# A change to a kernel

A Trainium2 kernel in raw Bass. Each change is traced through the code before it is run; then its result is given, and at the end why.

## The inputs

From the reference program:

~~~python
D_MODEL = 1024
BATCH = 1
SEQ = 512
DEPTH = 2
DEC_BATCH = 8
DEC_SEQ = 8
PAST_LEN = 4096
PAGE_SIZE = 128
EXPAND = 2
D_MIX = EXPAND * D_MODEL
HEAD_DIM = 64
H_A = D_MIX // (2 * HEAD_DIM)
H_B = D_MIX // (2 * HEAD_DIM)
H_KV_B = 2
R_B = H_B // H_KV_B
A_PATTERNS = ((128, 1), (512, 4), (2048, 16))
A_WINDOW = 2048
CMP_BLOCK = 32
CMP_HIDDEN = 128
SLC_BLOCK = 64
SLC_TOPN = 16
SLC_QBLOCK = 64
WIN_B = 512
WIN_QBLOCK = 128
C_DK = 128
C_DV = 128
H_C = D_MIX // C_DK
C_CHUNK = 64
N_EVEN = (DEPTH + 1) // 2
N_ODD = DEPTH // 2
ALPHA = (2 * DEPTH) ** 0.25
BETA = (8 * DEPTH) ** -0.25
SCALE = HEAD_DIM ** -0.5
LN_EPS = 1e-5
RMS_EPS = 1e-6
NEG = -1e30
FORCE = 1e4
AB_SIZES = (H_A * HEAD_DIM,) * 4 + (H_B * HEAD_DIM,) + (H_KV_B * HEAD_DIM,) * 6 + (H_B * HEAD_DIM, 3 * H_B)
AB_COLS = sum(AB_SIZES)
AB_OFFSETS = tuple(int(o) for o in np.cumsum(AB_SIZES)[:-1])
AB_VALUE_SLOTS = (2, 6, 8, 10)
kernel_name = 'hybrid_dilated_nsa_hgrn2_step'
~~~

The reference program's inputs, by name, type and shape:

~~~text
x_prompt: float32 [1, 512, 1024]
x_sample: float32 [8, 8, 1024]
cache_a_k: float32 [1, 8, 2048, 16, 64]
cache_a_v: float32 [1, 8, 2048, 16, 64]
cache_b_cmp_k: float32 [1, 320, 128, 2, 64]
cache_b_cmp_v: float32 [1, 320, 128, 2, 64]
cache_b_slc_k: float32 [1, 320, 128, 2, 64]
cache_b_slc_v: float32 [1, 320, 128, 2, 64]
cache_b_win_k: float32 [1, 8, 512, 2, 64]
cache_b_win_v: float32 [1, 8, 512, 2, 64]
state_c: float32 [1, 8, 16, 128, 128]
page_table: int32 [8, 32]
w_in_ab: float32 [1, 1024, 6960]
w_out_ab: float32 [1, 2048, 1024]
cmp_pe_k: float32 [1, 32, 64]
cmp_w1_k: float32 [1, 2048, 128]
cmp_w2_k: float32 [1, 128, 64]
cmp_pe_v: float32 [1, 32, 64]
cmp_w1_v: float32 [1, 2048, 128]
cmp_w2_v: float32 [1, 128, 64]
w_in_c: float32 [1, 1024, 8192]
c_norm_g: float32 [1, 2048]
w_out_c: float32 [1, 2048, 1024]
lb_param: float32 [2, 2048]
ln_g: float32 [2, 1024]
ln_b: float32 [2, 1024]
~~~

## The kernel

This version passes the check below. Parts that the changes do not touch are left out, as marked.

~~~python
from contextlib import ExitStack
import numpy as np
import concourse.bass as bass
from concourse import mybir
ALU = mybir.AluOpType
ACT = mybir.ActivationFunctionType
AX_X = mybir.AxisListType.X
F32 = mybir.dt.float32
I32 = mybir.dt.int32
U32 = mybir.dt.uint32
P = 128
D_MODEL = 1024
KD = D_MODEL // P
SEQ = 512
NB = 8
NT = 8
TS = NB * NT
TOK = SEQ + TS
TILES = SEQ // P
HD = 64
HA = 16
HB = 16
KVB = 2
RB = HB // KVB
PAST = 4096
PAGE = 128
WIN_A = 2048
WIN_B = 512
CB = 32
NBLK = PAST // CB
PBLK = SEQ // CB
NSEL = PAST // 64 + 1
CHID = 128
# ... lines 34 to 42 left out
QA, KA, VA, GA, QB = 0, 1024, 2048, 3072, 4096
KC, VC, KS, VS, KW, VW = 5120, 5248, 5376, 5504, 5632, 5760
GB, GL, AB_COLS = 5888, 6912, 6960
class Line:
    def __init__(self, eng, sem, start=0):
        self.eng, self.sem, self.start, self.steps = eng, sem, start, 0
# ... lines 49 to 52 left out
class Space:
# ... lines 54 to 65 left out
        for sem in Space.last.sems:
            sp.sem_clear(sem)
    def sb(self, name, shape, dt=F32):
        return self.stack.enter_context(self.nc.sbuf_tensor(f"{self.tag}_{name}", shape, dt))
    def bank(self, name, shape=(P, 512)):
        return self.stack.enter_context(self.nc.psum_tensor(f"{self.tag}_{name}", list(shape), F32))
    def sem(self, name):
        self.sems.append(self.sem_stack.enter_context(self.nc.semaphore(f"{self.tag}_{name}")))
        return self.sems[-1]
    def pool_dma_sem(self, name):
        return Space.kept.enter_context(self.nc.semaphore(f"{self.tag}_{name}"))
def turn_tokens(nc, rows, xT, ident, ident_in, page_loads, page_rows, ahead):
    with Space(nc, "t0") as s:
        x = s.sb("x", [P, TILES + 1, D_MODEL])
        turned = [s.bank(f"turned{b}", (P, 4, P)) for b in range(4)]
        x_ready = [s.sem(f"x_ready{m}") for m in range(TILES + 1)]
        turn_done, copied, ident_ready, pages_ready = (s.sem(n) for n in ("turn_done", "copied", "ident_ready", "pages_ready"))
        with nc.Block() as block:
            @block.sync
            def _(sp):
                sp.dma_start(ident[:, :], ident_in).then_inc(ident_ready, 16)
                for m, r in enumerate(rows):
                    sp.dma_start(x[0:r.shape[0], m, :], r).then_inc(x_ready[m], 16)
                for to, what, sem in ahead:
                    sp.dma_start(to, what).then_inc(sem, 16)
                for to, what in page_loads:
                    sp.dma_start(to, what, allow_slow_non_contiguous=True).then_inc(pages_ready, 16)
            @block.tensor
            def _(pe):
                pe.wait_ge(ident_ready, 16)
                for m, r in enumerate(rows):
                    n = r.shape[0]
                    pe.wait_ge(x_ready[m], 16)
                    for half in range(2):
                        t = 2 * m + half
                        if t >= 4:
                            pe.wait_ge(copied, t - 3)
                        for j in range(4):
                            k = 4 * half + j
                            last = nc.tensor.transpose(turned[t % 4][:, j, 0:n], x[0:n, m, k * P:(k + 1) * P],
                                                       ident[0:n, 0:n])
                        last.then_inc(turn_done, 1)
            @block.vector
            def _(dve):
                for m, r in enumerate(rows):
                    n = r.shape[0]
                    for half in range(2):
                        t = 2 * m + half
                        dve.wait_ge(turn_done, t + 1)
                        nc.vector.tensor_copy(xT[:, 4 * half:4 * half + 4, m * P:m * P + n],
                                              turned[t % 4][:, :, 0:n]).then_inc(copied, 1)
                idx, pages, per, rest = page_rows
                dve.wait_ge(pages_ready, 16 * len(page_loads))
                nc.vector.tensor_scalar(idx[:, :], pages[:, :], float(per), rest[:, 0:1], ALU.mult, ALU.add).then_inc(copied, 1)
                dve.wait_ge(copied, 2 * len(rows) + 1)
AB_UNITS = ([("b", KC, 408, 0, 0), ("b", KC + 408, 360, 0, 1)] + [("k", KA + 512 * i, 512, 0, i) for i in range(2)]
# ... lines 122 to 124 left out
def ab_loads(w_in, unit, w):
    wv = w_in.rearrange("e (k p) c -> p (e k) c", p=P)
    kind, c0, n, which, i = unit
    if kind in "qg" and which == 1:
        return [(w[:, k, :].rearrange("p (r g d) -> p r g d", g=KVB, d=HD)[:, :, g, :],
                 wv[:, k, c0 + 512 * g + P * i:c0 + 512 * g + P * i + P].rearrange("p (r d) -> p r d", d=HD)) for k in range(KD) for g in range(KVB)]
    if kind == "b" and i == 1:
        return [(w[:, :, 0:n], wv[:, :, c0:c0 + n]), (w[:, :, n:n + 48], wv[:, :, GL:GL + 48])]
    return [(w[:, :, 0:n], wv[:, :, c0:c0 + n])]
def project_ab(nc, xT, main, main_in, w_in, z, qT, gT, kv, kv_b, sgl, cmp_weights, pe_bias, pTc, vd, zs, ident, d, moved):
# ... lines 135 to 149 left out
        kind, c0, n, which, i = AB_UNITS[u]
# ... lines 151 to 160 left out
    stored = [Space.kept.enter_context(nc.semaphore(f"pab_stored{u}")) for u in range(2)]
# ... lines 162 to 165 left out
    n_published, n_moved = sum(len(x) for x in publish.values()), len(samples)
    published = Space.kept.enter_context(nc.semaphore("pab_published"))
    with Space(nc, "pab") as s:
# ... lines 169 to 173 left out
        w1 = gT[0][:, 0:4, :].rearrange("p a (b n) -> p (a b) n", n=CHID)
# ... lines 175 to 183 left out
        cw_in, cconst_in, w1_in = s.pool_dma_sem("cw_in"), s.pool_dma_sem("cconst_in"), s.pool_dma_sem("w1_in")
# ... lines 185 to 188 left out
        other_in, slot_in = s.sem("other_in"), [s.sem(f"slot_in{u}") for u in range(2)]
# ... lines 190 to 195 left out
        with nc.Block() as block:
            @block.sync
            def _(sp):
                def load(u):
                    sem = slot_in[u % 2] if u >= N_ROWS else (main_in, other_in)[u % 2]
                    for to, what in ab_loads(w_in, AB_UNITS[u], buffer(u)[0]):
                        sp.dma_start(to, what).then_inc(sem, 16)
# ... lines 203 to 213 left out
            def _(pe):
# ... lines 215 to 281 left out
                def rows(u):
# ... lines 283 to 385 left out
            def _(dve):
# ... lines 387 to 448 left out
                for n, (to, a, b) in enumerate(((T1[:, :, :], B12, B11), (T2[:, :, :], B22, T1[:, :, :]), (T4[:, :, :], B21, T2[:, :, :]), (B12, B22, B12))):
                    nc.vector.tensor_tensor(to, a, b, ALU.subtract).then_inc(tokens, 1)
                    dve.wait_ge(tokens, n + 1)
                line(nc.vector.memset(kc_p[:, :], 0.0))
                for u in range(NU):
                    (C11, C12, C21, C22), part, scale = places(u)
                    p0, d0 = PRODUCTS * u, DVE_READS * u
                    def add(out, bank, more):
                        nc.vector.scalar_tensor_tensor(out=out, in0=part(bank), scalar=scale, in1=more, op0=ALU.mult, op1=ALU.add).then_inc(dve_read, 1)
# ... lines 458 to 476 left out
            def _(pool):
                def load_first(u):
                    wa = cmp_weights[u][1]
                    pool.dma_start(w1, wa.rearrange("e (k p) n -> p (e k) n", p=P)).then_inc(w1_in, 16)
                def sum_of(to, a, b, op):
                    nc.gpsimd.tensor_tensor(to, a, b, op).then_inc(sums, 1)
                for u in range(NU):
# ... lines 484 to 508 left out
                    for name, src, c, n in publish.get(u - 1, ()):
                        pool.wait_ge(dve_read, DVE_READS * u)
                        pool.wait_ge(act_read, ACT_READS * u)
                        to = d[name].rearrange("e b (m p) h x -> p (e b m) (h x)", p=P)
                        pool.dma_start(to, src[:, :, c:c + n]).then_inc(published, 16)
    def move_rows(pool, n):
        if n == 0:
            rows_stored(pool)
        c, width, sample, rows = samples[n]
        out = d[f"out{sample}"].rearrange("e b t h d -> (e b) t (h d)")[:, rows - NT:rows, :]
        pool.dma_start(out, z[SEQ:TOK, c:c + width].rearrange("(b t) n -> b t n", t=NT)).then_inc(moved, 16)
    def all_moved(engine):
        engine.wait_ge(moved, 16 * n_moved)
    def all_published(engine):
        engine.wait_ge(published, 16 * n_published)
# ... lines 524 to 527 left out
class Norm:
    def __init__(self, nc, s, gain, bias, layer):
        self.nc = nc
        self.r = s.sb("r", [P, D_MODEL])
# ... lines 532 to 534 left out
        self.gain = s.sb("gain", [P, D_MODEL])
        self.bias = s.sb("bias", [P, D_MODEL])
# ... lines 537 to 539 left out
    def load(self, sp):
        sp.dma_start(self.gain[:, :], self.gain_row.broadcast_to([P, D_MODEL])).then_inc(self.gain_ready, 16)
        sp.dma_start(self.bias[:, :], self.bias_row.broadcast_to([P, D_MODEL])).then_inc(self.gain_ready, 16)
# ... lines 543 to 550 left out
        line(nc.vector.bn_aggr(self.mv[0:n, :], self.stats[0:n, :, :]))
        nc.vector.tensor_scalar(self.rstd[0:n, 0:1], self.mv[0:n, 1:2], LN_EPS, None, ALU.add).then_inc(self.var_ready, 1)
        dve.wait_ge(self.std_ready, m + 1)
        line(nc.vector.reciprocal(self.rstd[0:n, 0:1], self.rstd[0:n, 1:2]))
        line(nc.vector.tensor_scalar(self.r[0:n, :], self.r[0:n, :], self.mv[0:n, 0:1], self.rstd[0:n, 0:1],
                                     ALU.subtract, ALU.mult))
        line(nc.vector.tensor_tensor(self.r[0:n, :], self.r[0:n, :], self.gain[0:n, :], ALU.mult))
# ... lines 558 to 564 stand in the diff
    LAG, RING, TURNED, BEHIND = 3, 4, 4, 5
    ORDER = (1, 3, 0, 2)
    with Space(nc, "ap") as s:
        bias = [s.sb(f"bias{u}", [P, 2, SEQ]) for u in range(2)]
        kT_a = [s.sb(f"kTa{u}", [P, SEQ]) for u in range(2)]
        kT_b = {"S": s.sb("kTs", [P, SEQ]), "W": s.sb("kTw", [P, SEQ])}
        sc = [[s.sb(f"sc{u}{h}", [P, SEQ]) for h in range(2)] for u in range(RING)]
        pT = [s.sb(f"pT{u}", [P, 2 * SEQ]) for u in range(TURNED)]
        nmax, den, rden = (s.sb(n, [P, RING, 2]) for n in ("nmax", "den", "rden"))
# ... lines 574 to 594 left out
        def keys_of(u):
            kind, p, grp = UNITS[u]
# ... lines 597 to 602 left out
        with nc.Block() as block:
            @block.sync
            def _(sp):
                def store(grp):
                    sp.wait_ge(o_read, grp + 1)
                    sp.dma_start(out[grp], gT[grp // 8][:, grp % 8, :]).then_inc(stored, 16)
                for grp in range(16):
                    if grp >= 2:
                        sp.wait_ge(s_read, 8 * (grp - 1 if grp - 2 < 8 else 8 + 2 * (grp - 9)))
# ... lines 612 to 617 stand in the diff
                ahead(sp)
                for grp in range(12, 16):
                    store(grp)
            @block.tensor
            def _(pe):
                def scores(i):
                    u, m, cols = job(i)
                    kind, p, grp = UNITS[u]
                    if i % TILES == 0 and u in KEYS_OF:
                        pe.wait_ge(key_ready, n_keys[u])
                    for h in range(2):
# ... lines 629 to 631 left out
                        nc.tensor.matmul(bS[i % 2][h][:, 0:cols], qT[0 if kind == "A" else 1][r, p, m * P:(m + 1) * P],
                                         keys_of(u)[r, 0:cols], start=True, stop=True).then_inc(s_done, 1)
                def turn(i):
# ... lines 635 to 640 left out
                    for h in range(2):
                        for j in range(m + 1):
                            for half in range(2):
                                r, at = slice(HD * half, HD * half + HD), (h * (m + 1) + j) * HD
                                last = nc.tensor.transpose(bT[half][:, at:at + HD], sc[i % RING][h][r, j * P:(j + 1) * P], ident[r, r])
                                if h == 1 and j == m:
                                    last.then_inc(t_done[half], 1)
                def turn_keys(u):
                    kind, p, grp = UNITS[u]
# ... lines 650 to 659 left out
                def weigh(i):
                    u, m, cols = job(i)
                    kind, p, grp = UNITS[u]
# ... lines 663 to 665 left out
                    if i % TILES == 0:
                        if kind != "W" and grp >= 2:
                            pe.wait_ge(o_read, grp - 1)
# ... lines 669 to 692 left out
            def _(act):
                for i in STEPS:
# ... lines 695 to 701 left out
                    if 0 <= i < NJ:
                        u, m, cols = job(i)
                        for h in range(2):
                            act.wait_ge(s_read, 2 * i + h + 1)
                            at = sc[i % RING][h][:, 0:cols]
                            nc.scalar.activation(at, at, ACT.Exp, bias=nmax[:, i % RING, h:h + 1], scale=-1.0,
                                                 accum_out=den[:, i % RING, h:h + 1]).then_inc(exp_done, 1)
# ... lines 709 to 717 left out
            def _(dve):
                for i in STEPS:
                    if 0 <= i < NJ:
                        u, m, cols = job(i)
                        kind, p, grp = UNITS[u]
                        if i % TILES == 0 and kind != "W":
                            dve.wait_ge(bias_in[grp % 2], 16 * (grp // 2) + 16)
                        for h in range(2):
                            dve.wait_ge(s_done, 2 * i + h + 1)
                            if i >= RING and h == 0:
                                dve.wait_ge(t_done[0], place[i - RING] + 1)
                                dve.wait_ge(t_done[1], i - RING + 1)
                            nc.vector.tensor_tensor_reduce(out=sc[i % RING][h][:, 0:cols], in0=bS[i % 2][h][:, 0:cols],
                                                           in1=bias[grp % 2][:, h, SEQ - cols:SEQ], scale=-1.0, scalar=3e38,
                                                           op0=ALU.add, op1=ALU.min,
                                                           accum_out=nmax[:, i % RING, h:h + 1]).then_inc(s_read, 1)
                    if 0 <= i - 1 < NJ:
                        dve.wait_ge(exp_done, 2 * i)
                        if i - 1 >= RING:
                            dve.wait_ge(p_ready, 2 * (i - 1 - RING) + 2)
# ... lines 738 to 745 left out
                    if 0 <= i - BEHIND - 1 < NJ and (i - BEHIND - 1) % TILES == TILES - 1:
                        u = (i - BEHIND - 1) // TILES
                        kind, p, grp = UNITS[u]
# ... lines 749 to 754 left out
            def _(pool):
                for i in range(NJ):
                    u, m, cols = job(i)
                    kind, p, grp = UNITS[u]
# ... lines 759 to 770 left out
def merge_ahead(h, w_rows, ahead):
    return ([(ahead[:, k * D_MODEL:(k + 1) * D_MODEL], w_rows[k * P:(k + 1) * P, :]) for k in range(MERGE_W)]
            + [(ahead[:, MERGE_W * D_MODEL + k * SEQ:MERGE_W * D_MODEL + (k + 1) * SEQ], h[k]) for k in range(MERGE_H)])
MERGE_W, MERGE_H = 3, 2
def merge(nc, h, z, o_a, o_cmp, o_slc, o_win, x_prompt, x_sample, w_out, ln_g, ln_b, x1, x1T, ident, arena, ahead_in, rows_stored, loads, next_weights, kept_rows, kept_in):
    n, rows = TS, slice(SEQ, TOK)
    with Space(nc, "mab") as s:
        ahead = arena[0]
# ... lines 779 to 781 left out
        hT = [ahead[:, MERGE_W * D_MODEL + k * SEQ:MERGE_W * D_MODEL + (k + 1) * SEQ] if k < MERGE_H else hT_rest[:, k - MERGE_H, :] for k in range(16)]
        ins, gl = s.sb("ins", [n, 6, D_MODEL]), s.sb("gl", [n, 3, HB])
        sig, sgl = s.sb("sig", [n, 2, D_MODEL]), s.sb("sgl", [n, 3, HB])
# ... lines 785 to 795 left out
        with nc.Block() as block:
# ... lines 797 to 829 left out
            def _(act):
                act.wait_ge(in_ready, 16 * 7)
                nc.scalar.activation(sig[:, :, :], ins[:, 0:2, :], ACT.Sigmoid).then_inc(sig_ready, 1)
                nc.scalar.activation(sgl[:, :, :], gl[:, :, :], ACT.Sigmoid).then_inc(sig_ready, 1)
# ... lines 834 to 884 left out
            def _(pe):
# ... lines 886 to 908 left out
                for k in range(16):
# ... lines 910 to 913 left out
                    if k >= 12:
# ... lines 915 to 920 left out
                        for j in range(4):
                            c = (4 * (b % 2) + j) * P
                            last = nc.tensor.transpose(bank[:, j, 0:n], ins[:, 2 - b // 2, c:c + P], ident[0:n, 0:n])
# ... lines 924 to 939 left out
class Count:
    def __init__(self, start=0):
        self.start, self.n = start, 0
    def next(self):
        self.n += 1
        return self.start + self.n
# ... lines 946 to 961 stand in the diff
        kT = [s.sb(f"kT{u}", [P, NP, 2 * P]) for u in range(3)]
        sc = [s.sb(f"sc{u}", [P, KEYS]) for u in range(2)]
        pT, pT_new = s.sb("pT", [P, NK, P]), s.sb("pT_new", [NT, P])
        bias, own = s.sb("bias", [P, KEYS]), s.sb("own", [P, 4, HD])
        nmax3, nmax, den, rden = s.sb("nmax3", [P, 3]), s.sb("nmax", [P, 1]), s.sb("den", [P, 1]), s.sb("rden", [P, 1])
        wide = s.sb("wide", [P, 4, HD])
# ... lines 968 to 974 stand in the diff
            s.sem(n) for n in ("bias_ready", "zeroed", "scored", "s_read", "max_ready", "exp_done"))
        den_ready, weighed, o_read, wide_ready, on_ready = (s.sem(n) for n in ("den_ready", "weighed", "o_read", "wide_ready", "on_ready"))
        parts = [(0, n) for n in range(NF)]
# ... lines 978 to 983 stand in the diff
                both(engine, turned, key_fill(b, n, 1) + 1)
            else:
                engine.wait_ge(weighed, NF * b + n - NF + 1)
        def last_read(engine, slot):
            for i in (slot, slot + 1):
                freed(engine, max(at for at in range(len(parts)) if at % RING == i))
# ... lines 990 to 996 left out
        with nc.Block() as block:
            @block.sync
            def _(sp):
                def load(at):
                    b, n = parts[at]
                    slot, f = ring[at % RING], n % NF
                    big, last = (kc, kl) if n < NF else (vc, vl)
                    if at == NF:
                        both(sp, turned, 1)
                    if at >= RING:
                        freed(sp, at - RING)
                    if f < 4:
                        sp.dma_start(slot[:, :, :], big[b, :, 2 * f:2 * f + 2, :]).then_inc(slot_in[at % RING], 16)
                    else:
                        sp.dma_start(slot[:, :, :].rearrange("p r c -> p (r c)"), last[b, 96:128, 1, :, :]).then_inc(slot_in[at % RING], 16)
                def store(b):
                    sp.wait_ge(on_ready, b + 1)
# ... lines 1014 to 1022 stand in the diff
                    if b < NB:
                        if b >= 2:
                            sp.wait_ge(weighed, NF * (b - 1))
                        sp.dma_start(v_new[b % 2][:, :], z[SEQ + b * NT:SEQ + (b + 1) * NT, VA:VA + D_MODEL]).then_inc(new_in[b % 2], 16)
                    if b >= 4:
                        store(b - 4)
                for slot, w, arrived in next_weights:
                    last_read(sp, slot)
                    sp.dma_start(homes[slot // 2][0:HD, :].rearrange("d (c n) -> d c n", n=CHID),
                                 w.rearrange("e (c d) n -> d (e c) n", d=HD)).then_inc(arrived, 16)
                for slot, w, arrived in next_weights:
                    sp.wait_ge(arrived, 16)
                    sp.dma_start(homes[slot // 2][HD:P, :], homes[slot // 2][0:HD, :]).then_inc(arrived, 16)
# ... lines 1036 to 1038 left out
            def _(pool):
                for slot, rows, arrived in next_rows:
                    last_read(pool, slot)
                    pool.indirect_dma_start(homes[slot // 2], None, rows.rearrange("e n (s c) g d -> (e n s) (c g d)", c=CB),
                                            bass.IndirectOffsetOnAxis(ap=idx[:, 0:1], axis=0)).then_inc(arrived, 16)
            @block.tensor
            def _(pe):
# ... lines 1046 to 1049 left out
                def keys(b, f):
                    at = place[b, f]
                    pe.wait_ge(slot_in[at % RING], 16 * (at // RING) + 16)
# ... lines 1053 to 1061 left out
                def scores(b, f):
# ... lines 1063 to 1065 left out
                    for half in range(2):
                        for c in range(4):
                            j, rows = 2 * c + half, slice(QUAD * c, QUAD * (c + 1))
                            last = nc.tensor.matmul(bS[f // 2][rows, 2 * P * (f % 2):2 * P * (f % 2 + 1)], q_own[:, b, j, :],
                                                    kT[(NF * b + f) % 3][:, j, :], start=(half == 0), stop=(half == 1))
                    if f == NF - 1:
                        for half in range(2):
                            for c in range(4):
                                j, rows = 2 * c + half, slice(QUAD * c, QUAD * (c + 1))
# ... lines 1075 to 1077 left out
                def turn_weights(b):
                    pe.wait_ge(exp_done, b + 1)
                    for i in range(2):
# ... lines 1081 to 1087 left out
                        if i == 1:
                            for half in range(2):
                                r = slice(HD * half, HD * half + HD)
                                nc.tensor.transpose(pair[half][0:NT, 2 * HD:3 * HD], sc[b % 2][r, NK * P:KEYS], ident[r, r]).then_inc(turned[half], 1)
                def weigh(b):
# ... lines 1093 to 1096 left out
                    for c in range(4):
                        rows, cols = slice(QUAD * c, QUAD * (c + 1)), slice(4 * HD * c, 4 * HD * (c + 1))
                        nc.tensor.matmul(bO[rows, 0:4 * HD], pT_new[:, rows], v_new[b % 2][:, cols], start=True, stop=False)
                    for f in range(NF):
                        at = place[b, NF + f]
                        pe.wait_ge(slot_in[at % RING], 16 * (at // RING) + 16)
                        for t in range(2):
                            for c in range(4):
                                rows, cols = slice(QUAD * c, QUAD * (c + 1)), slice(4 * HD * c, 4 * HD * (c + 1))
# ... lines 1106 to 1108 left out
                pe.wait_ge(new_in_ring, 32)
# ... lines 1110 to 1125 left out
            def copy_key(eng, copy, half, b, f):
                for i in range(2):
                    n = key_fill(b, f, i)
                    eng.wait_ge(turned[half], n + 1)
                    if NF * b + f >= 3:
                        eng.wait_ge(scored, NF * b + f - 2)
                    to = kT[(NF * b + f) % 3][:, 4 * i:4 * i + 4, :].rearrange("p j (t h k) -> p j t h k", t=2, h=2)[:, :, :, half, :]
                    copy(to, bT[n % 2][half][:, :].rearrange("p (j t k) -> p j t k", j=4, t=2)).then_inc(copied[half], 1)
            def copy_weights(eng, copy, half, b):
                r = slice(HD * half, HD * half + HD)
                for i in range(2):
                    n = weight_fill(b, i)
                    eng.wait_ge(turned[half], n + 1)
                    if b >= 1:
                        eng.wait_ge(weighed, NF * b)
# ... lines 1141 to 1160 left out
            def _(dve):
# ... lines 1162 to 1182 left out
                for half in range(2):
                    for hh in range(2):
                        r, at = slice(HD * hh, HD * hh + HD), 2 * NT * half + NT * hh
                        to = q_own[r, :, :, at:at + NT].rearrange("p b (c s) t -> p b c s t", s=2)[:, :, :, half, :]
# ... lines 1187 to 1212 left out
def compress_sample(nc, z, pools, idx, weights, pe_bias, x, x_in, kc, vc, next_rows, first, first_in, qd, kT_new, loads, ident, w1, w1_in, x_first_in):
    NU, FILLS, EACH = 2 * NB, 4, 8
    pool_rows = [p.rearrange("e n (s c) g d -> (e n s) (c g d)", c=CB) for p in pools]
    with Space(nc, "cmp") as s:
        q = s.sb("q", [TS, RB, KVB, HD])
        k_old = s.sb("k_old", [TS, 2, P])
        xT = [s.sb(f"xT{u}", [P, CB, P]) for u in range(2)]
# ... lines 1220 to 1227 left out
        with nc.Block() as block:
# ... lines 1229 to 1257 left out
            def _(pe):
                def fill(i, f):
# ... lines 1260 to 1265 left out
                    rows = first[0] if i == 1 else x[u]
# ... lines 1267 to 1343 left out
            def _(dve):
# ... lines 1345 to 1354 left out
                def queries():
                    dve.wait_ge(setup, 1)
                    dve.wait_ge(zeroed, 1)
                    for g in range(KVB):
                        rows = slice(g * HD, (g + 1) * HD)
# ... lines 1360 to 1373 left out
def attend_sample_b(nc, z, pools, idx, win_k, win_v, first, first_in, second, kc, vc, qd, kT_new, consts, const_ready, o_cmp, o_slc, o_win, ident, ahead):
# ... lines 1375 to 1379 left out
    with Space(nc, "sb") as s:
        xk, xv = ([x, y] for x, y in zip(first, second))
        xwk, xwv = ([s.sb(f"{n}{u}", [P, 4, P]) for u in range(2)] for n in ("xwk", "xwv"))
        v_new = [s.sb(f"v_new{u}", [NT, 2, P]) for u in range(2)]
# ... lines 1384 to 1429 left out
        with nc.Block() as block:
            @block.sync
            def _(sp):
                def load(b):
                    u = b % 2
                    if b >= 2:
                        sp.wait_ge(o_done, b - 1)
                    sp.dma_start(xwk[u][:, :, :], wk[b]).then_inc(w_in[u], 16)
                    sp.dma_start(xwv[u][:, :, :], wv[b]).then_inc(w_in[u], 16)
                    for j, c in enumerate((VS, VW)):
                        sp.dma_start(v_new[u][:, j, :], z[SEQ + b * NT:SEQ + (b + 1) * NT, c:c + P]).then_inc(w_in[u], 16)
# ... lines 1441 to 1790 left out
def first_head(w_in, ahead):
    wv = w_in.rearrange("e (k p) (s c) -> p (e k) s c", p=P, s=4)
    to = ahead[:, :].rearrange("p (s k c) -> p s k c", s=4, k=KD)
    return [(to[:, at], wv[:, :, c, 0:P]) for c, at in enumerate((1, 2, 0, 3))]
def recurrence(nc, xT, w_in, consts, const_ready, state0, state_p, state_s, oT, ident, moves, arena, ahead_in, next_weights, next_rows, next_in, bR, spare, spare_free):
# ... lines 1796 to 1799 left out
    with Space(nc, "rec") as s:
# ... lines 1801 to 1830 left out
        rows = [s.sb(f"rows{u}", [P, 2 * P]) for u in range(2)]
# ... lines 1832 to 1837 left out
        stored, moved = s.pool_dma_sem("stored"), s.pool_dma_sem("moved")
# ... lines 1839 to 2379 left out
    def all_stored(sp):
        sp.wait_ge(stored, 32 * HC)
        sp.wait_ge(moved, 16 * 4 * NB)
# ... lines 2383 to 2467 left out
SCRATCH = {"z": (TOK, AB_COLS), "h": (16, P, SEQ), "x1": (TILES, P, D_MODEL)}
for _n in ("oA", "ocmp", "oslc", "owin"):
    SCRATCH[_n] = (TOK, D_MODEL)
def old_rows(d):
    pairs = []
    for src, dst, rows in ((d["cache_a_k"], d["out4"], WIN_A), (d["cache_a_v"], d["out5"], WIN_A),
                           (d["cache_b_win_k"], d["out16"], WIN_B), (d["cache_b_win_v"], d["out17"], WIN_B)):
        flat = "e b r h d -> (e b) r (h d)"
        pairs.append((dst.rearrange(flat)[:, 0:rows - NT], src.rearrange(flat)[:, NT:rows]))
    return pairs
def build(nc, d):
    with ExitStack() as top:
        Space.kept, Space.last = top, None
        def keep(stack, name, shape, dt=F32):
            return stack.enter_context(nc.sbuf_tensor(name, shape, dt))
        def sem(name):
            return top.enter_context(nc.semaphore(name))
        arena = [keep(top, f"arena{i}", [P, 4 * D_MODEL]) for i in range(3)]
        ahead = arena[0]
        ident = keep(top, "ident", [P, P])
        pe_bias = [keep(top, f"pe_bias{u}", [P, 1]) for u in range(2)]
        idx, pages = (keep(top, n, [P, NB], I32) for n in ("page_idx", "pages"))
        rest = keep(top, "place_in_page", [P, 1])
        per = PAGE // CB
        page_loads = [(pages[r:P:per, :], d["page_table"].rearrange("b j -> j b")) for r in range(per)] + [(rest[:, :], d["block_of_page"])]
        xp = d["x_prompt"].rearrange("b (m p) c -> (b m) p c", p=P)
        xp2, xs2 = d["x_prompt"].rearrange("b t c -> (b t) c"), d["x_sample"].rearrange("b t c -> (b t) c")
# ... lines 2495 to 2554 stand in the diff
        x1 = keep(top, "x1", [P, TILES + 1, D_MODEL])
        x1T = keep(top, "x1T", [P, KD, TOK])
        x1_kept = [sem(f"x1_kept{u}") for u in range(2)]
        def rows_stored(sp):
            a_stored(sp)
            b_stored(sp)
        def load_consts(sp):
            for to, what in rec_consts:
                sp.dma_start(to[:, :], what).then_inc(rec_const_ready, 16)
            sp.dma_start(lbp[:, :, :], d["lb_param"].rearrange("l (h p) -> p l h", p=P), allow_slow_non_contiguous=True).then_inc(rec_const_ready, 16)
            sp.dma_start(gain[:, :], d["c_norm_g"].rearrange("e (h p) -> p (e h)", p=P), allow_slow_non_contiguous=True).then_inc(rec_const_ready, 16)
        def load_head(sp):
            for to, what in first_head(d["w_in_c"], ahead):
                sp.dma_start(to, what).then_inc(rec_in, 16)
        out_rows = [a[:, k * D_MODEL:(k + 1) * D_MODEL] for a in arena[0:2] for k in range(4)]
        def load_out(sp, first, arrived):
            for k in range(first, first + 4):
                sp.dma_start(out_rows[k], d["w_out_c"].rearrange("e r c -> (e r) c")[k * P:(k + 1) * P, :]).then_inc(arrived, 16)
        merge(nc, d["h"], d["z"], d["oA"], d["ocmp"], d["oslc"], d["owin"], xp2, xs2, d["w_out_ab"], d["ln_g"], d["ln_b"], x1, x1T, ident,
              arena, merge_in, rows_stored, load_consts, load_head, d["x1"], x1_kept)
        oT = keep(top, "oT", [P, HC, TOK])
        three = [top.enter_context(nc.psum_tensor(f"three{i}", [P, 512], F32)) for i in range(3)]
        rec_stored = recurrence(nc, x1T, d["w_in_c"], [to for to, what in rec_consts] + [lbp, gain], rec_const_ready,
                                d["state_c"].rearrange("e b h k v -> (e b) h k v"),
                                d["out18"].rearrange("e b h k v -> (e b h) k v"), d["out19"].rearrange("e b h k v -> (e b) h k v"),
                                oT, ident, old_rows(d), arena, rec_in,
                                [lambda sp: load_out(sp, 0, out_in[0]), lambda sp: load_out(sp, 4, out_in[1])], out_rows, out_in, three, [x1[:, m, :] for m in range(TILES)], x1_kept)
# ... lines 2582 to 2635 left out
    for name, shape in SCRATCH.items():
        d[name] = nc.dram_tensor(f"scratch_{name}", shape, F32, kind="Internal").ap()
    for i, shape in enumerate(OUT_SHAPES):
# ... lines 2639 to 2642 left out
~~~

## The check

Each version is built for the chip and then run in the instruction-level simulator with its race detector on. The run must end, and the outputs must be finite and agree with the reference within bounds. A version can fail by a data race, a semaphore race, a deadlock, NaN or inf, wrong values, a read of memory that it has not written, or a refusal by the build. The simulator fills memory that was never written with NaN and refuses most reads of bytes that still belong to an earlier tile. The race detector takes semaphore waits and drains, with what follows from them, as order. Queue order serves between TensorE's matmuls and transposes, except in the row-tile case below; on another engine it does not order a compute instruction's write after an earlier compute instruction's read, whatever the distance. It also counts as data races, when nothing orders them, two engines on one PSUM bank and 32-partition quadrant, reads included; two matmuls from different row tiles of one tiling mode into one bank and quadrant; and two Pool instructions in which different Q7 cores both read or both write the same 16 partitions, the cores being counted from each operand's start partition. A wait on an engine's compute instruction covers its earlier compute instructions. Most reads of SBUF or PSUM bytes last written under another tensor's name are refused, padding included.

## Change 1, to the kernel above

~~~diff
--- before.py
+++ after.py
@@ -558,7 +558,7 @@
     def scalar(self, act, m, n):
         act.wait_ge(self.var_ready, m + 1)
         self.nc.scalar.activation(self.rstd[0:n, 1:2], self.rstd[0:n, 0:1], ACT.Sqrt).then_inc(self.std_ready, 1)
-def attend_prompt(nc, qT, gT, kv, kv_b, sgl, pTc, vd, ident, bias_p, out, n_moved, move_rows, all_moved, ahead):
+def attend_prompt(nc, qT, gT, kv, kv_b, sgl, pTc, vd, ident, bias_p, out, n_moved, move_rows, all_moved, early, ahead):
     UNITS = [("A", p, p) for p in range(8)] + [(kind, r, 8 + r) for r in range(RB) for kind in "SW"]
     NU, NJ = len(UNITS), TILES * len(UNITS)
     KEYS_OF = {u for u, (kind, p, grp) in enumerate(UNITS) if kind == "A" or p == 0}
@@ -612,6 +612,8 @@
                     sp.dma_start(bias[grp % 2][:, :, :], bias_p[grp]).then_inc(bias_in[grp % 2], 16)
                     if grp == 2:
                         s.clear_last(sp)
+                    if grp == 3:
+                        early(sp)
                     if grp >= 4:
                         store(grp - 4)
                 sp.wait_ge(pv_done, TILES * 8)
@@ -946,16 +948,16 @@
 def cache_parts(cache):
     return (cache.rearrange("e b (p r) h d -> (e b) p r (h d)", r=16),
             cache.rearrange("e b (a s q r) h d -> (e b) a s q (r h d)", s=2, q=4, r=2))
-def attend_sample_a(nc, z, cache_k, cache_v, o, on, ident, consts, arena, later, ring_in, new_in_ring, idx, next_rows, next_weights):
+def attend_sample_a(nc, z, cache_k, cache_v, o, on, ident, consts, arena, late, ring_in, late_in, new_in_ring, idx, next_rows, next_weights):
     NP, NF, NK, RING = HA // 2, 5, 10, 13
     KEYS = NK * P + NT
     QUAD = 4 * NT
     (kc, kl), (vc, vl) = cache_parts(cache_k), cache_parts(cache_v)
     with Space(nc, "sa") as s:
-        homes = [a[:, :] for a in arena] + [a[:, :, :].rearrange("p c k -> p (c k)") for a in later]
+        v_new = [s.sb(f"v_new{u}", [NT, D_MODEL]) for u in range(2)]
+        homes = [a[:, :] for a in arena] + [late[:, 4 * D_MODEL * u:4 * D_MODEL * (u + 1)] for u in range(2)]
         ring = [a[:, 2 * D_MODEL * i:2 * D_MODEL * (i + 1)].rearrange("p (r k) -> p r k", r=2) for a in homes for i in range(2)]
         ring += [s.sb(f"ring{i}", [P, 2, D_MODEL]) for i in range(10, RING)]
-        v_new = [s.sb(f"v_new{u}", [NT, D_MODEL]) for u in range(2)]
         q, k_new = (ring[NF][0:TS, i, :] for i in range(2))
         q_own = s.sb("q_own", [P, NB, NP, QUAD])
         kT_new = s.sb("kT_new", [P, NP, TS])
@@ -968,7 +970,7 @@
         bT = [[s.bank(f"bT{w}{half}") for half in range(2)] for w in range(2)]
         bS = [s.bank(f"bS{i}") for i in range(3)]
         bO = s.bank("bO")
-        slot_in = ring_in + [s.sem(f"slot_in{i}") for i in range(NF, RING)]
+        slot_in = ring_in + [s.sem("slot_in5")] + late_in + [s.sem(f"slot_in{i}") for i in range(10, RING)]
         new_in, turned, copied = ([s.sem(f"{n}{u}") for u in range(2)] for n in ("new_in", "turned", "copied"))
         stored = [s.pool_dma_sem(f"stored{u}") for u in range(2)]
         bias_ready, zeroed, scored, s_read, max_ready, exp_done = (
@@ -978,6 +980,7 @@
         for b in range(1, NB + 1):
             parts += [(b, n) for n in range(NF - 1) if b < NB] + [(b - 1, NF + n) for n in range(NF)] + [(b, NF - 1) for _ in range(b < NB)]
         place = {part: at for at, part in enumerate(parts)}
+        there = [0, 1, 2, 3, 4, 6, 7, 8, 9]
         def freed(engine, at):
             b, n = parts[at]
             if n < NF:
@@ -1014,9 +1017,10 @@
                     sp.dma_start(o[SEQ + b * NT:SEQ + (b + 1) * NT, :].rearrange("t (h d) -> h t d", d=HD), on[b % 2][:, :]).then_inc(stored[b % 2], 16)
                 sp.dma_start(bias[:, :], consts["bias_a_s"]).then_inc(bias_ready, 16)
                 sp.dma_start(own[:, :, :].rearrange("p h d -> p (h d)"), consts["own_head"]).then_inc(bias_ready, 16)
+                load(10)
                 for b in range(NB + 1):
                     for at, part in enumerate(parts):
-                        if at >= NF and part in ([(b, n) for n in range(NF)] + [(b - 1, NF + n) for n in range(NF)]):
+                        if at not in there + [10] and part in ([(b, n) for n in range(NF)] + [(b - 1, NF + n) for n in range(NF)]):
                             load(at)
                     if b == 0:
                         s.clear_last(sp)
@@ -2495,60 +2499,66 @@
         x_rows = [xp[m] for m in range(TILES)] + [xs2]
         moved, w_first_in = sem("moved"), sem("w_first_in")
         cmp_weights = ((d["cmp_pe_k"], d["cmp_w1_k"], d["cmp_w2_k"]), (d["cmp_pe_v"], d["cmp_w1_v"], d["cmp_w2_v"]))
-        with ExitStack() as s:
-            hT = [keep(s, f"gT{i}", [P, 8, SEQ]) for i in range(2)]
-            kv = [a[:, :].rearrange("p (m c) -> p m c", m=TILES) for a in arena[0:2]]
-            qT = [arena[2][:, :].rearrange("p (g t) -> p g t", g=8), keep(s, "qT1", [P, 8, SEQ])]
-            kv_b = keep(s, "kv_b", [P, TILES, GB - KC + 3 * HB])
-            sgl = keep(s, "sgl", [P, TILES, 3 * HB])
-            pTc = [keep(s, f"pTc{g}", [P, SEQ]) for g in range(KVB)]
-            vd = keep(s, "vd", [P, KVB, P // PBLK, HD])
-            zs = [keep(s, f"zs{u}", [P, 256]) for u in range(2)]
-            with ExitStack() as s2:
-                xT, main = keep(s2, "xT", [P, KD, TOK]), keep(s2, "pab_w", [P, 7 * D_MODEL])
-                first_unit = [(to, what, w_first_in) for to, what in
-                              ab_loads(d["w_in_ab"], AB_UNITS[0], main[:, 0:4096].rearrange("p (k c) -> p k c", k=KD))]
-                turn_tokens(nc, x_rows, xT, ident, d["ident"], page_loads, (idx, pages, per, rest), first_unit)
-                n_moved, move_rows, all_moved, all_published, z_stored = project_ab(nc, xT, main, w_first_in, d["w_in_ab"], d["z"], qT, hT, kv, kv_b, sgl, cmp_weights, pe_bias, pTc, vd, zs,
-                                    ident, d, moved)
-            ring_in, new_in_ring = [sem(f"ring_in{i}") for i in range(5)], sem("new_in_ring")
-            def load_keys(sp):
-                all_published(sp)
-                z_stored(sp)
-                kc, kl = cache_parts(d["cache_a_k"])
-                slots = [a[:, 2 * D_MODEL * i:2 * D_MODEL * (i + 1)] for a in arena for i in range(2)]
-                for i, c in enumerate((QA, KA)):
-                    sp.dma_start(slots[5][0:TS, i * D_MODEL:(i + 1) * D_MODEL], d["z"][SEQ:TOK, c:c + D_MODEL]).then_inc(new_in_ring, 16)
-                for f in range(4):
-                    sp.dma_start(slots[f].rearrange("p (r c) -> p r c", r=2), kc[0, :, 2 * f:2 * f + 2, :]).then_inc(ring_in[f], 16)
-                sp.dma_start(slots[4], kl[0, 96:128, 1, :, :]).then_inc(ring_in[4], 16)
-            h_stored = attend_prompt(nc, qT, hT, kv, kv_b, sgl, pTc, vd, ident, d["bias_p"], d["h"], n_moved, move_rows, all_moved, load_keys)
-        w_out_ab = d["w_out_ab"].rearrange("e r c -> (e r) c")
-        merge_in, rec_in, rec_const_ready = (sem(n) for n in ("merge_ahead_in", "rec_w0_in", "rec_const_ready"))
-        out_in = [sem(f"out_ahead_in{i}") for i in range(2)]
-        with ExitStack() as s:
-            x_cmp = [arena[i][:, :].rearrange("p (c k) -> p c k", k=P) for i in (1, 0)]
-            first = [keep(s, f"first_{n}", [P, CB, P]) for n in "kv"]
-            w1 = [arena[2][:, :].rearrange("p (c n) -> p c n", n=CHID), first[1]]
-            w1_in, x_first_in = [sem(f"cmp_w1{u}_in") for u in range(2)], sem("cmp_x_first_in")
-            x_cmp_in = [sem(f"cmp_x{u}_in") for u in range(2)]
-            cmp_rows, slc_rows = (d["cache_b_cmp_k"], d["cache_b_cmp_v"]), (d["cache_b_slc_k"], d["cache_b_slc_v"])
-            on = [keep(s, f"oA_rows{u}", [P, HD]) for u in range(2)]
-            a_stored = attend_sample_a(nc, d["z"], d["cache_a_k"], d["cache_a_v"], d["oA"], on, ident, d, arena, first, ring_in, new_in_ring, idx,
-                                       ((2, cmp_rows[0], x_cmp_in[0]), (6, cmp_rows[1], x_first_in)), ((4, cmp_weights[0][1], w1_in[0]), (8, cmp_weights[1][1], w1_in[1])))
-            kc, vc = (keep(s, n, [P, NB, P]) for n in ("kc", "vc"))
-            first_in, sb_const_ready = [sem(f"first_{n}_in") for n in "kv"], sem("sb_const_ready")
-            qd, kT_new = keep(s, "qd", [P, NB, KVB, RB, NT]), keep(s, "kT_new", [P, 2, TS])
-            sb_consts = [(keep(s, f"sb_{n}", [P, d[n].shape[1]]), d[n]) for n in ("slc_base", "slc_slope", "slc_new", "bias_win_s", "group_sum")]
-            compress_sample(nc, d["z"], cmp_rows, idx, cmp_weights, pe_bias, x_cmp, x_cmp_in, kc, vc, slc_rows, first, first_in,
-                            qd, kT_new, [(to[:, :], what, sb_const_ready) for to, what in sb_consts], ident, w1, w1_in, x_first_in)
-            arena, ahead = arena[::-1], arena[2]
-            def load_merge(sp):
-                h_stored(sp)
-                for to, what in merge_ahead(d["h"], w_out_ab, ahead):
-                    sp.dma_start(to, what).then_inc(merge_in, 16)
-            b_stored = attend_sample_b(nc, d["z"], slc_rows, idx, d["cache_b_win_k"], d["cache_b_win_v"], first, first_in, x_cmp, kc, vc, qd, kT_new,
-                                       [to for to, what in sb_consts], sb_const_ready, d["ocmp"], d["oslc"], d["owin"], ident, load_merge)
+        with ExitStack() as until_merge:
+            late = keep(until_merge, "late", [P, 8 * D_MODEL])
+            first = [late[:, 4 * D_MODEL * u:4 * D_MODEL * (u + 1)].rearrange("p (c k) -> p c k", c=CB) for u in range(2)]
+            with ExitStack() as s:
+                hT = [keep(s, f"gT{i}", [P, 8, SEQ]) for i in range(2)]
+                kv = [a[:, :].rearrange("p (m c) -> p m c", m=TILES) for a in arena[0:2]]
+                qT = [arena[2][:, :].rearrange("p (g t) -> p g t", g=8), keep(s, "qT1", [P, 8, SEQ])]
+                kv_b = keep(s, "kv_b", [P, TILES, GB - KC + 3 * HB])
+                sgl = keep(s, "sgl", [P, TILES, 3 * HB])
+                pTc = [keep(s, f"pTc{g}", [P, SEQ]) for g in range(KVB)]
+                vd = keep(s, "vd", [P, KVB, P // PBLK, HD])
+                zs = [keep(s, f"zs{u}", [P, 256]) for u in range(2)]
+                with ExitStack() as s2:
+                    xT, main = keep(s2, "xT", [P, KD, TOK]), late[:, 0:7 * D_MODEL]
+                    first_unit = [(to, what, w_first_in) for to, what in
+                                  ab_loads(d["w_in_ab"], AB_UNITS[0], main[:, 0:4096].rearrange("p (k c) -> p k c", k=KD))]
+                    turn_tokens(nc, x_rows, xT, ident, d["ident"], page_loads, (idx, pages, per, rest), first_unit)
+                    n_moved, move_rows, all_moved, all_published, z_stored = project_ab(nc, xT, main, w_first_in, d["w_in_ab"], d["z"], qT, hT, kv, kv_b, sgl, cmp_weights, pe_bias, pTc, vd, zs,
+                                        ident, d, moved)
+                ring_in, late_in, new_in_ring = [sem(f"ring_in{i}") for i in range(5)], [sem(f"late_in{i}") for i in range(4)], sem("new_in_ring")
+                def load_late(sp):
+                    (kc, kl), (vc, vl) = cache_parts(d["cache_a_k"]), cache_parts(d["cache_a_v"])
+                    for i, rows in enumerate([kc[1, :, 2 * f:2 * f + 2, :] for f in (1, 2, 3)] + [vc[0, :, 0:2, :]]):
+                        sp.dma_start(late[:, 2 * D_MODEL * i:2 * D_MODEL * (i + 1)].rearrange("p (r c) -> p r c", r=2), rows).then_inc(late_in[i], 16)
+                def load_keys(sp):
+                    all_published(sp)
+                    z_stored(sp)
+                    kc, kl = cache_parts(d["cache_a_k"])
+                    slots = [a[:, 2 * D_MODEL * i:2 * D_MODEL * (i + 1)] for a in arena for i in range(2)]
+                    for i, c in enumerate((QA, KA)):
+                        sp.dma_start(slots[5][0:TS, i * D_MODEL:(i + 1) * D_MODEL], d["z"][SEQ:TOK, c:c + D_MODEL]).then_inc(new_in_ring, 16)
+                    for f in range(4):
+                        sp.dma_start(slots[f].rearrange("p (r c) -> p r c", r=2), kc[0, :, 2 * f:2 * f + 2, :]).then_inc(ring_in[f], 16)
+                    sp.dma_start(slots[4], kl[0, 96:128, 1, :, :]).then_inc(ring_in[4], 16)
+                h_stored = attend_prompt(nc, qT, hT, kv, kv_b, sgl, pTc, vd, ident, d["bias_p"], d["h"], n_moved, move_rows, all_moved, load_late, load_keys)
+            w_out_ab = d["w_out_ab"].rearrange("e r c -> (e r) c")
+            merge_in, rec_in, rec_const_ready = (sem(n) for n in ("merge_ahead_in", "rec_w0_in", "rec_const_ready"))
+            out_in = [sem(f"out_ahead_in{i}") for i in range(2)]
+            with ExitStack() as s:
+                x_cmp = [arena[i][:, :].rearrange("p (c k) -> p c k", k=P) for i in (1, 0)]
+                w1 = [arena[2][:, :].rearrange("p (c n) -> p c n", n=CHID), first[1]]
+                w1_in, x_first_in = [sem(f"cmp_w1{u}_in") for u in range(2)], sem("cmp_x_first_in")
+                x_cmp_in = [sem(f"cmp_x{u}_in") for u in range(2)]
+                cmp_rows, slc_rows = (d["cache_b_cmp_k"], d["cache_b_cmp_v"]), (d["cache_b_slc_k"], d["cache_b_slc_v"])
+                on = [keep(s, f"oA_rows{u}", [P, HD]) for u in range(2)]
+                a_stored = attend_sample_a(nc, d["z"], d["cache_a_k"], d["cache_a_v"], d["oA"], on, ident, d, arena, late, ring_in, late_in, new_in_ring, idx,
+                                           ((2, cmp_rows[0], x_cmp_in[0]), (6, cmp_rows[1], x_first_in)), ((4, cmp_weights[0][1], w1_in[0]), (8, cmp_weights[1][1], w1_in[1])))
+                kc, vc = (keep(s, n, [P, NB, P]) for n in ("kc", "vc"))
+                first_in, sb_const_ready = [sem(f"first_{n}_in") for n in "kv"], sem("sb_const_ready")
+                qd, kT_new = keep(s, "qd", [P, NB, KVB, RB, NT]), keep(s, "kT_new", [P, 2, TS])
+                sb_consts = [(keep(s, f"sb_{n}", [P, d[n].shape[1]]), d[n]) for n in ("slc_base", "slc_slope", "slc_new", "bias_win_s", "group_sum")]
+                compress_sample(nc, d["z"], cmp_rows, idx, cmp_weights, pe_bias, x_cmp, x_cmp_in, kc, vc, slc_rows, first, first_in,
+                                qd, kT_new, [(to[:, :], what, sb_const_ready) for to, what in sb_consts], ident, w1, w1_in, x_first_in)
+                arena, ahead = arena[::-1], arena[2]
+                def load_merge(sp):
+                    h_stored(sp)
+                    for to, what in merge_ahead(d["h"], w_out_ab, ahead):
+                        sp.dma_start(to, what).then_inc(merge_in, 16)
+                b_stored = attend_sample_b(nc, d["z"], slc_rows, idx, d["cache_b_win_k"], d["cache_b_win_v"], first, first_in, x_cmp, kc, vc, qd, kT_new,
+                                           [to for to, what in sb_consts], sb_const_ready, d["ocmp"], d["oslc"], d["owin"], ident, load_merge)
         rec_consts = [(keep(top, "scan_on", [P, TOK]), d["scan_on"]), (keep(top, "pair_all", [P, SEQ], I32), d["pair_all"]),
                       (keep(top, "pair_own", [TS, TS], I32), d["pair_own"][0:TS, 0:TS]), (keep(top, "row_own", [TS, NB // 2]), d["row_own"])]
         lbp, gain = keep(top, "lbp", [P, 2, HC]), keep(top, "norm_gain", [P, HC])
~~~

### Trace

1. Hunks in order.
- `attend_prompt` gains the parameter `early`.
- It calls `early(sp)` at `grp == 3`, just after the `clear_last` of `grp == 2`.
- `attend_sample_a` takes `late` and `late_in`. `v_new` is now allocated before `ring10..12`, and `homes[3..4]` become halves of `late`.
- `slot_in` becomes `ring_in` (0-4), one `slot_in5`, `late_in` (6-9) and own semaphores for 10-12.
- `there` lists parts that are already loaded.
- `load(10)` is issued first, and the loop skips `there + [10]`.
- `build` keeps `late` [128, 8192] from the projection until the merge. `main` is `late[:, 0:7168]` and `first` is two views of `late`. `load_late` sends four DMAs on `late_in`.

2. Does `load_late` bring the parts that the ring expects? `parts` starts with (0,0)..(0,4) at 0-4. For b=1 it adds (1,0)..(1,3) at 5-8, (0,5)..(0,9) at 9-13, and (1,4) at 14. Slots 6, 7, 8 therefore need `kc[1, :, 2f:2f+2, :]` for f = 1, 2, 3, and slot 9 needs (0,5), where f = 0 and the source is `vc[0, :, 0:2, :]`. The list in `load_late` is exactly that. Destination i is columns 2048*i to 2048*(i+1) of `late`. The ring takes homes[3] = columns 0-4095 as slots 6 and 7, and homes[4] = 4096-8191 as slots 8 and 9. The places agree, and both shapes are [128, 2, 1024].

3. Do the semaphore counts agree? The reader waits `slot_in[at % RING], 16 * (at // RING) + 16`. Slot 6, at=6, wants 16, and `late_in[0]` gets 16 from `load_late`. The next use is at=19, which wants 32; `load(19)` increments `slot_in[6]`, the same `late_in[0]`, to 32. Could `clear_last` zero `late_in`? It clears `Space.last.sems`, and `late_in` comes from `sem(...)` on `top`, which is in no Space list. `slot_in[10]` belongs to the current space, so the clear at b=0 after `load(10)` does not touch it. The list has 5+1+4+3 = 13 entries, equal to `RING`.

4. Is any part skipped or loaded twice? At b=0 the candidates are 0-4, all in `there`. At b=1 the candidates are 5-14; 6-10 are skipped, leaving 5, 11, 12, 13 and 14. Part 5 still waits `both(sp, turned, 1)` before overwriting `q` and `k_new`. Part 13 frees part 0 and part 14 frees part 1. At b=2 the candidates start at 15 and none is skipped; part 19 frees part 6, so the reload of a late slot waits for its reader. The last trip, b=8, loads value parts only, with `freed` each time. `load(10)` has 10 < 13, so it waits on nothing, and no earlier part has used slot 10.

5. Is `late` free when `load_late` writes at grp 3? Its previous user is `main`, in `project_ab`: weight loads and GpSimd's sums write it, and TensorE and GpSimd read it. That Block has ended and another runs. Before the change, `main`'s bytes were returned and became available to `attend_prompt`, so the end of the Block was already what separated the two. Inside `attend_prompt` no printed line touches `late`. At grp 3 the semaphores cleared at grp 2 belong to the earlier space, and `late_in` has no other incrementer until part 19.

6. Names. Bytes of slots 6-9 are written by DMA under `late` and read under `late`; later `first` and `w1[1]` are views of the same tensor. The indirect gather into `homes[3]` and the weight load into `homes[4]` wait `last_read` of slots (6,7) and (8,9). The views have 4096 columns per half, so `p (c k)` with c=32 gives k=128, the old shape of `first`. A slice with a row pitch of 8192 still steps one row in dim 0.

7. Space in `attend_prompt`, since `late` now stays live there.
- Arenas 49152, `ident` 512, small ones about 100, `late` 32768.
- `gT` 32768, `qT1` 16384, `kv_b` 4*816*4 = 13056, `sgl` 768, `pTc` 4096, `vd` 4096, `zs` 2048. Subtotal about 155750.
- Space "ap": `bias` 8192, `kT_a` 4096, `kT_b` 4096, `sc` 16384, `pT` 16384, small 96.

The total is about 204998 bytes. The Trainium skill's SBUF page gives about 208 KiB usable, 212992. About 7.8 KiB remain for lines 574-594, which are left out, so this cannot be closed fully. `project_ab` grows by 4 KiB (32 against 28), and its own buffers are left out too. `attend_sample_a` holds the same amount as before.

8. The new early writes: which earlier readers lie beneath `v_new` and `ring10`? If allocation is stacked, the freed area begins at `gT0`. `on` takes 512 bytes, `v_new` 8192, then `ring10` covers 8704-16895, that is gT groups 4 to 7 and the first 512 bytes of group 8. The stores of `out[grp]` read those by DMA, and their completion is waited by `h_stored` only much later. Can `load(10)` overtake the store of group 8? That store is issued in the trip grp=12, before the bias loads of groups 13-15 complete and are waited on by VectorE. The DMA page says that a later descriptor's completion means an earlier one on the same engine and queue has finished reading. All are 128-partition transfers on SP, so all spread over the same 16 engines. VectorE's `bias_in` wait for group 13 therefore covers the reads of groups 0-8, and the Block's end passes that on.

9. Correction to the scope of step 8: stores 12-15 come after `ahead(sp)` and read the last 8 KiB of `gT1`. In the new layout `ring12` (25088-33279) and 512 bytes of `ring11` lie there. Their first loads, 11 and 12, come after part 5's wait on `turned`. The former `first[1]` lay over `gT1` as well, with slot 9 over groups 12-15, and was loaded behind the same wait. What orders that pair, perhaps the Block's end, is not printed. The exposure is unchanged in kind, and the move of `v_new` keeps the unwaited loads off groups 12-15.

10. Does `early` block SP? It has no waits, so no cycle arises: four DMAs are queued and SP goes on. The later bias loads interleave with them. Removing slots 6-9 from the loop removes no waits, because their first trip had none beyond part 5's.

11. Scope and semaphores. `rec_consts` are kept after `until_merge` closes, so the stacks nest. Four semaphores move from the space to `top`, four more live afterwards; the total cannot be formed.

12. Weighing: parts, counts, names and slot reuse all close. The riskiest access is `load(10)` with the moved `v_new` over the old `gT`, closed by VectorE's `dve.wait_ge(bias_in[grp % 2], 16 * (grp // 2) + 16)` for later groups. Behind it stand a build refusal for SBUF space in the unseen part of "ap" or "pab", then a race with the last output stores. The forecast is a pass.

Verdict before the run: it passes the check (chance of passing: 74 in 100).

### Result

The version passed the check. It also gave the right result on a Trainium2 chip.

## Why change 1 passed

A near version failed with a data race:

~~~text
RaceCondition: Single-core race (core 0)
WRITE(sa_v_new0) without proper synchronization with prior op READ(gT1) that updates ap_stored to 224, but this WRITE only waited on ap_stored >= 176. Both are SDMA packets (numbered per (queue, engine) ring, over the whole run, in the order their producers registered them): prior is packets on HWDGE queue of SP (qSPDynamicHW) engines 0,1,2,3,4,5,6,7,8,9,10,11,12,13,14,15 (#255 on engine 0); current is packets on HWDGE queue of SP (qSPDynamicHW) engines 0,1,2,3,4,5,6,7 (#261 on engine 0): the two DMAs spray these bytes over their engines differently (or the simulator does not know which engine [cut]
[cut]
~~~

From that version to this one:

~~~diff
--- before.py
+++ after.py
@@ -955,8 +955,8 @@
     (kc, kl), (vc, vl) = cache_parts(cache_k), cache_parts(cache_v)
     with Space(nc, "sa") as s:
+        v_new = [s.sb(f"v_new{u}", [NT, D_MODEL]) for u in range(2)]
         homes = [a[:, :] for a in arena] + [late[:, 4 * D_MODEL * u:4 * D_MODEL * (u + 1)] for u in range(2)]
         ring = [a[:, 2 * D_MODEL * i:2 * D_MODEL * (i + 1)].rearrange("p (r k) -> p r k", r=2) for a in homes for i in range(2)]
         ring += [s.sb(f"ring{i}", [P, 2, D_MODEL]) for i in range(10, RING)]
-        v_new = [s.sb(f"v_new{u}", [NT, D_MODEL]) for u in range(2)]
         q, k_new = (ring[NF][0:TS, i, :] for i in range(2))
         q_own = s.sb("q_own", [P, NB, NP, QUAD])
~~~

The easiest place to break is the reuse of the old `gT` bytes by `attend_sample_a`. With `gT0` as base (likely, stacked allocation), each group takes 2048 bytes, and stores 12-15 are issued last, after `ahead(sp)`.

At b = 0 the loads into `v_new` wait on no store. They cover 8 partitions, hence engines 0-7, while a store of `gT` covers 128 partitions on 16 engines. Ring order therefore does not join them.

In the near version `on` took 512 bytes and the three rings 24576, so `v_new0` lay at 25088-29183, over groups 12-14. The message fits: `ap_stored` 224 is the fourteenth store, group 13. The 176 is eleven stores, groups 0-10, those queued before the bias load of group 15 that VectorE awaits.

With `v_new` allocated first, its two tiles lie at 512-8703, over groups 0-4, inside that cover. `ring10` at 8704-16895 reaches only group 8. `ring11` and `ring12` take the late groups. Their loads are 128-partition SP transfers like the stores, so each engine likely meets the earlier read first on its ring. The deciding rule comes from the message, and the DMA page supports its read side: on one engine's queue, a later descriptor's completion shows that an earlier one has finished reading, though not writing. A different spray takes that away.

The trace in hindsight. The forecast was right. Steps 8 and 9 decided it: the bias wait covers the early stores, and "the move of `v_new` keeps the unwaited loads off groups 12-15" is the very difference from the near version.

Step 9 is false in "What orders that pair, perhaps the Block's end, is not printed". The printed shapes give 128 partitions on SP for stores and for loads 11 and 12; per-ring order is the likely protection. The Block's end is not the order: the near version's load also came after it and, by the message, had waited on 176 only.

Step 7 rested on left-out buffers; its 204998 bytes recount to about that, and the build settles the space doubt. The semaphore total of step 11 is settled likewise.

To carry over. When allocation order changes over memory that late DMA stores still read, place each new tile by bytes, and check whether its first load is ordered by a wait or covers the same partitions on the same queue and sprays these bytes over the engines in the same way; an 8-partition load is not held behind a 128-partition store.
